# A change to a kernel

A Trainium2 kernel in raw Bass. Each change is traced through the code before it is run; then its result is given, and at the end why.

## The inputs

From the reference program:

~~~python
D_MODEL = 1024
BATCH = 1
SEQ = 2048
DEPTH = 2
DEC_BATCH = 8
DEC_SEQ = 16
PAST_LEN = 128
CHUNK = 64
N_PAST_CHUNKS = 8
PAST_BAND = N_PAST_CHUNKS * CHUNK
BAND = (N_PAST_CHUNKS + 1) * CHUNK
MIX_WIDTH = 3 * D_MODEL // 4
X_WIDTH = D_MODEL // 4
D_INNER = MIX_WIDTH + X_WIDTH
HD_A = 64
H_A = MIX_WIDTH // HD_A
REL_CLIP = 128
DK_B = 128
DV_B = 128
H_B = MIX_WIDTH // DK_B
H_X = 4
HD_X = X_WIDTH // H_X
N_MEM = 256
N_MIXERS = 2
N_A = (DEPTH + 1) // 2
N_B = DEPTH // 2
D_PROJ = 3 * MIX_WIDTH + X_WIDTH + D_INNER
EPS = 1e-6
NEG = -1e30
F32 = jnp.float32
kernel_name = 'hybrid_streaming_encoder_step'
_drawn_inputs = setup_inputs
def setup_inputs(seed: int = 0) -> dict:
    key = jax.random.key(seed)
    ks = jax.random.split(key, 18)
    band_len = min(PAST_BAND, PAST_LEN)
    def nrm(k, shape, s=1.0):
        return s * jax.random.normal(k, shape, F32)
    return {
        'x_prompt': nrm(ks[0], (BATCH, SEQ, D_MODEL)),
        'x_sample': nrm(ks[1], (DEC_BATCH, DEC_SEQ, D_MODEL)),
        'cache_a_k': nrm(ks[2], (N_A, DEC_BATCH, band_len, H_A, HD_A)),
        'cache_a_v': nrm(ks[3], (N_A, DEC_BATCH, band_len, H_A, HD_A)),
        'state_b': nrm(ks[4], (N_B, DEC_BATCH, H_B, DK_B, DV_B), 0.3),
        'cache_mem_k': nrm(ks[5], (DEPTH, DEC_BATCH, N_MEM, H_X, HD_X)),
        'cache_mem_v': nrm(ks[6], (DEPTH, DEC_BATCH, N_MEM, H_X, HD_X)),
        'mem_prompt': nrm(ks[7], (BATCH, N_MEM, D_MODEL)),
        'ln_g': 1.0 + nrm(ks[8], (DEPTH, D_MODEL), 0.02),
        'w_in': nrm(ks[9], (DEPTH, D_MODEL, D_PROJ), D_MODEL ** -0.5),
        'w_out': nrm(ks[10], (DEPTH, D_INNER, D_MODEL), D_INNER ** -0.5),
        'rel_bias_table': nrm(ks[11], (N_A, H_A, 2 * REL_CLIP + 1), 0.5),
        'lower_bounds': nrm(ks[12], (N_B, MIX_WIDTH)),
        'hgrn_norm_g': 1.0 + nrm(ks[13], (N_B, MIX_WIDTH), 0.02),
        'mem_norm_g': 1.0 + nrm(ks[14], (DEPTH, D_MODEL), 0.02),
        'w_mem_kv': nrm(ks[15], (DEPTH, D_MODEL, 2 * X_WIDTH), D_MODEL ** -0.5),
        'final_g': 1.0 + nrm(ks[16], (D_MODEL,), 0.02),
    }
def setup_inputs(seed=0):
    import zlib
    import numpy as np
    out = dict(_drawn_inputs(seed))
    spreads = {}
    factors = {'hgrn_norm_g': 6.024, 'mem_norm_g': 2.773, 'final_g': 2.858}
    for name, (base, spread) in spreads.items():
        noise = np.random.default_rng([zlib.crc32(name.encode()), seed]).standard_normal(out[name].shape)
        drawn = base * np.exp(spread * noise) if base else spread * noise
        out[name] = __import__('jax').numpy.asarray(drawn.astype(out[name].dtype))
    for name, factor in factors.items():
        out[name] = (out[name] * factor).astype(out[name].dtype)
    return out
~~~

## The kernel

This version passes the check below. Parts that the changes do not touch are left out, as marked.

~~~python
from contextlib import ExitStack
import concourse.bass as bass
from concourse import mybir
F32 = mybir.dt.float32
F32R = mybir.dt.float32r
U32 = mybir.dt.uint32
ALU = mybir.AluOpType
ACT = mybir.ActivationFunctionType
AX_X = mybir.AxisListType.X
P = 128
D = 1024
KD = D // P
# ... lines 13 to 16 left out
SB, SL = 8, 16
MIX = 768
MG = MIX // P
# ... lines 20 to 23 left out
NG = (3 * MIX + XW + D) // P
# ... lines 25 to 32 left out
PASSES, TERMS, WPAIRS = NT // 4, 7, NG // 2
STEPS = TERMS * WPAIRS
ORDER = [0, 1, 2] + list(range(GG // 2, NG // 2)) + list(range(3, GG // 2))
def place(step):
    p, r = divmod(step, STEPS)
# ... lines 38 to 70 left out
class Semaphores:
    def __init__(self, nc, software):
        self.nc, self.held, self.ctx, self._software = nc, [], ExitStack(), software
    def __enter__(self):
        return self
    def __call__(self, name):
        self.held.append(self.ctx.enter_context(self.nc.semaphore(name)))
        return self.held[-1]
    def software(self, name):
        return self._software.enter_context(self.nc.semaphore(name))
# ... lines 81 to 95 left out
        self.sem, self.loads = sem(name), []
# ... lines 97 to 101 left out
class Keep:
# ... lines 103 to 106 left out
    def borrow(self, sb_in):
        with ExitStack() as shadow:
            self.wkv = [sb_in(shadow)(f"bg_wkvb{i}", [P, 2, 2 * XW]) for i in (2, 3)]
# ... lines 110 to 112 left out
class Early:
    COUNT, TILES = 5, [TS, 0, 1, 2, 3]
    def __init__(self, nc, sem, sb_far, small, w_in, neg_half):
        x4 = sb_far("np_x4", [P, 4, D])
        self.x = [sb_far("np_xs", [P, D])[:]] + [x4[:, i] for i in range(4)]
# ... lines 118 to 120 left out
        self.junk = sb_far("np_junk", [P, D], mybir.dt.bfloat16)
# ... lines 122 to 130 left out
    def mean(self, nc, dve, t):
        dve.wait_ge(self.s_sq, t + 1)
        nc.vector.tensor_scalar(self.ms[:, t:t + 1], self.ss[:, t:t + 1], 1.0 / D, EPS, ALU.mult, ALU.add).then_inc(self.s_ms, 1)
# ... lines 134 to 144 left out
class Opening:
    RING = 5
    SWIDE = 2 * P + P
    def __init__(self, sem, sb, far):
        sb("pb_hold0", [P, (KD - 1) * D])
# ... lines 150 to 152 left out
        sb("pb_hold1", [P, (KD - 1) * D + MG * self.RING * P])
        self.vring = sb("pb_v", [P, self.RING, MIX])
# ... lines 155 to 159 left out
        self.HELD = self.RING * MIX + 2 * KD * P + MG * P + 2 * P + MG * P + KD * P
# ... lines 161 to 177 left out
    def load(self, sp, v, l, n):
# ... lines 179 to 182 left out
        def part(src, g, i):
            return src[:, SB * i:SB * (i + 1), g * P:(g + 1) * P]
        for at, to, src, done in ((0, self.raw[0], part(mk, 0, 0), self.s_raw[0]), (1, self.raw[1], part(mk, 0, 1), self.s_raw[0]),
# ... lines 186 to 188 left out
                                  (6, self.vspare[:, 2], part(mv, 1, 0), self.s_val[1]),
                                  (7, self.q[:], cols(GQ, MG), self.s_ldq), (8, self.xq[:], cols(GX, 2), self.s_ldq),
                                  (9, self.vT[:], cols(GV, MG), self.s_ldv),
                                  (10, self.gate[:, 0:2], cols(GG + MG, 2), self.s_ldg),
                                  (11, self.gate[:, 2:KD], cols(GG, MG), self.s_ldg),
                                  (12, self.k2, ak[:, :, 0:P], self.s_raw[2]), (13, self.v2, av[:, :, 0:P], self.s_val[2])):
# ... lines 195 to 201 stand in the diff
        self.qm = {m: sb(f"sm_q{m}", [P, MIX])[:] for m in (1, 2, 4, 8)}
# ... lines 203 to 210 stand in the diff
        self.qm[16], self.km[16] = (far(f"sm_{n}16", [P, MIX])[:] for n in "qk")
        self.qm[0], self.km[0], self.km[1], self.tm[1] = self.q, self.k, self.k, self.f
        self.s_ld, self.s_li, self.s_lx, self.s_lvals = (sem(f"sm_{n}") for n in ("ld", "li", "lx", "lvals"))
        self.s_lk = [sem(f"sm_lk{i}") for i in range(2)]
# ... lines 215 to 220 stand in the diff
        dve.wait_ge(self.s_ld, 48)
        nc.vector.tensor_tensor(self.qm[1], self.q, self.f, ALU.mult).then_inc(self.s_q1, 1)
    def step(self, nc, dve, i):
        m, two = 1 << (i - 1), self.two
        if i == 1:
            dve.wait_ge(self.s_q1, 1)
# ... lines 227 to 229 left out
        n = MIX // (2 * m)
# ... lines 231 to 245 left out
class Halves:
# ... lines 247 to 254 left out
    def slot(self, i, sb, shadowed):
        n, l = HALF + (SHALF if i < TERMS else 0), self.l
        self.hi[i] = sb(f"x{l}_hi{i}", [P, 4, n], F32R)
        with ExitStack() as shadow:
            self.sum[i] = shadowed(shadow)(f"x{l}_sum{i}", [P, 4, n])
        self.lo[i] = sb(f"x{l}_lo{i}", [P, 4, n], F32R)
    def raws(self, sb, shadowed):
        l = self.l
        with ExitStack() as shadow:
            self.raw0 = {(r, h): shadowed(shadow)(f"x{l}_raw0{r}{h}", [P, 4, HALF + SHALF]) for r in range(2) for h in range(2)}
# ... lines 265 to 295 left out
class Terms:
# ... lines 297 to 300 left out
    def __init__(self, sem, l, w_in, tsum):
# ... lines 302 to 307 left out
        self.s_dve, self.s_pool, self.s_hi, self.s_lo, self.s_mm, self.s_free = (
# ... lines 309 to 311 left out
    def raws(self, buf, ahead):
        self.raw.append(buf)
        self.first.append(ahead)
        ahead.loads = [(buf[:], self.pairs[ORDER[len(self.raw) - 1]])]
    def term(self, j, sb, shadowed):
        l = self.l
        self.hi[j] = sb(f"pj{l}_wh{j}", [P, 4, P], F32R)
        with ExitStack() as shadow:
            self.sum[j] = shadowed(shadow)(f"pj{l}_wt{j}", [P, 4, P])
# ... lines 321 to 337 left out
    def freed(self, eng, step):
        old = step - TERMS
        if 0 <= old < self.whole:
            eng.wait_ge(self.s_mm, old + 1)
# ... lines 342 to 368 left out
    def high(self, nc, act, step):
        p, c, j = place(step)
        wait(act, self.s_mm, step - TERMS + 1)
# ... lines 372 to 385 left out
class Room:
# ... lines 387 to 390 left out
    def more(self, l, sb):
        self.out.append(sb(f"pj{l}_out2", [P, 2, self.WIDE]))
# ... lines 393 to 397 left out
        self.eng, self.sem, self.n = eng, sem, 0
# ... lines 399 to 402 left out
def hybrid_encoder(nc, x_prompt, x_sample, cache_a_k, cache_a_v, state_b, cache_mem_k, cache_mem_v, mem_prompt,
                   ln_g, w_in, w_out, rel_bias_table, lower_bounds, hgrn_norm_g, mem_norm_g, w_mem_kv, final_g,
                   y_prompt, y_sample, a_k_prompt, a_v_prompt, b_state_prompt, mem_k_prompt, mem_v_prompt,
                   a_k_sample, a_v_sample, b_state_sample):
    top = ExitStack()
    with top, nc.allow_non_contiguous_dma(reason="channel vectors onto partitions, and the small bias table"):
        def dram(name, shape):
            return nc.dram_tensor(name, shape, F32, kind="Internal").ap()
        def sb_in(ctx):
            return lambda name, shape, dt=F32: ctx.enter_context(nc.sbuf_tensor(name, shape, dt))
        def sb_far_in(ctx):
            return lambda name, shape, dt=F32: ctx.enter_context(nc.sbuf_tensor(name, shape, dt, side="right"))
        def ps_in(ctx):
            return lambda name, shape, dt=F32: ctx.enter_context(nc.psum_tensor(name, shape, dt))
        software = top.enter_context(ExitStack())
        sb = sb_in(top)
        proj = dram("proj", (NG, P, NTOK))
        kgate = dram("kgate", (MG, P, NTOK))
        x_mid = dram("x_mid", (NT + 1, P, D))
# ... lines 422 to 431 left out
        seqmask = sb("seqmask", [P, SB])
# ... lines 433 to 440 left out
        band = ExitStack()
        sem_band = band.enter_context(Semaphores(nc, software))
        with ExitStack() as ctx:
            with Semaphores(nc, software) as sem:
                sb0 = sb_in(ctx)
                with ExitStack() as shadow:
                    opening = Opening(sem_band, sb_in(shadow), sb_far_in(shadow))
                with ExitStack() as shadow:
                    keep = Keep(sem, sb_in(shadow))
# ... lines 450 to 463 left out
        with Semaphores(nc, software) as sem3, ExitStack() as memory:
            with ExitStack() as outer:
                with Semaphores(nc, software) as sem1:
                    with ExitStack() as shadow:
                        early = Early(nc, sem1, sb_far_in(shadow), small, w_in, neg_half)
# ... lines 469 to 471 left out
                    with ExitStack() as shadow:
                        samp = Sample(sem2, sb_in(shadow), sb_far_in(shadow))
                    with ExitStack() as ctx:
# ... lines 475 to 480 left out
                        nat1 = far1("pj1_nat1", [P, D])
                        far1("pj1_wraw0_held", [P, KD, 2 * P])
                        far1("np_junk_held", [P, D], mybir.dt.bfloat16)
                        room.junk = early.junk
                        x.raws(sb1, sb_in)
                        room.nat = [sb1("pj1_nat0", [P, D]), nat1]
# ... lines 487 to 494 left out
                        for i in (1, 2, 0, 4, 5, 6):
                            x.slot(i, sb1, sb_in)
                        sb1("pj1_shift1", [P, 16])
                        for j in range(1, TERMS):
                            w.term(j, sb1, sb_in)
                        room.sums(1, sb1)
                        room.more(1, sb1)
                        project(nc, 1, sem1, ps_in, locals(), x, w, lambda t: x_mid[t], proj, None, room, early, samp, None)
                woh = sb_in(memory)("woh1", [P, KD, D], F32R)
                with ExitStack() as shadow:
                    wor = sb_in(shadow)("wor1", [P, KD, D])
                wol = sb_in(memory)("wol1", [P, KD, D], F32R)
                o_s = sb_far_in(memory)("o_s1", [P, D])
                ahead = Next(sem3, sb_in(memory))
                sample_mix(nc, sem2, sb_in, sb_far_in, ps_in, locals(), o_s, woh, wol, wor, samp, ahead)
            prompt_hgrn(nc, 1, sem3, sb_in, ps_in, locals(), o_s, woh, wol, wor, ahead)
def begin(nc, sem, sb_in, ps_in, v, x, w, x_of, keep):
    ident, g_ln, g_mem, g_hgrn, lb, lb1 = (v[n] for n in ("ident", "g_ln", "g_mem", "g_hgrn", "lb", "lb1"))
    neg_half, seqmask, mem_kT, mem_v, ext_row = (v[n] for n in ("neg_half", "seqmask", "mem_kT", "mem_v", "ext_row"))
    extv, kv, s_row, s_out = keep.extv, keep.kv, keep.s_row, keep.s_out
# ... lines 515 to 538 left out
    with ExitStack() as ctx:
        sb, ps = sb_in(ctx), ps_in(ctx)
        gall = sb("bg_gall", [44, P])
        tab = sb("bg_tab", [HA, 2 * CLIP + 1])
        xt = [sb(f"bg_x{i}", [P, D]) for i in range(RING)]
        sq = sb("bg_sq", [P, D], mybir.dt.bfloat16)
# ... lines 545 to 550 left out
        with nc.Block() as block:
# ... lines 552 to 644 left out
            def _(pool):
# ... lines 646 to 651 left out
                link(nc.gpsimd.affine_select(out=seqmask[:], in_=seqmask[:], compare_op=ALU.is_ge, fill=0.0,
                                             base=0, pattern=[[-SL, SB]], channel_multiplier=1))
                link(nc.gpsimd.affine_select(out=seqmask[:], in_=seqmask[:], compare_op=ALU.is_ge, fill=0.0,
                                             base=SL - 1, pattern=[[SL, SB]], channel_multiplier=-1))
# ... lines 656 to 659 left out
            def _(dve):
                link = Chain(dve, c_dve)
                def mean(s):
                    dve.wait_ge(s_sq, s + 1)
                    nc.vector.tensor_scalar(ms[:, s:s + 1], ss[:, s:s + 1], 1.0 / D, EPS, ALU.mult, ALU.add).then_inc(s_ms, 1)
# ... lines 665 to 778 left out
def project(nc, l, sem, ps_in, v, x, w, x_of, proj, keep, room, early, samp, opening):
    ident, g_ln, neg_half = v["ident"], v["g_ln"], v["neg_half"]
    ALL, TILES = PASSES * STEPS, 4 * (PASSES - 1)
    s_cp, s_cb, s_sig, s_post = (sem(f"pj{l}_{n}") for n in ("cp", "cb", "sig", "post"))
    s_mm = w.s_mm
    s_st = samp.s_store if l else opening.s_st
    s_st2 = samp.s_store2 if l else None
# ... lines 786 to 818 left out
    with ExitStack() as ctx:
        ps = ps_in(ctx)
        if room is None:
            room, sb = Room(), v["sb_in"](ctx)
            with ExitStack() as shadow:
                room.last = v["sb_in"](shadow)(f"pj{l}_sig_last", [P, 2, room.WIDE])
            room.nat = [sb(f"pj{l}_nat{i}", [P, D]) for i in range(2)]
            room.outs(l, sb)
            room.junk = sb(f"pj{l}_junk", [P, D], mybir.dt.bfloat16)
# ... lines 828 to 852 left out
        else:
            last = PASSES * WPAIRS - 1
            samp.stores = [stored(max(q for q in range(last + 1) if q % NOUT == i)) for i in range(NOUT)]
            samp.stores2 = [gates_stored(last + 1, b) for b in range(2)]
        with nc.Block() as block:
            @block.sync
            def _(sp):
# ... lines 860 to 876 left out
                def load_sample(c, j):
                    tok = slice(SEQ, NTOK)
                    if (c, j) == (1, 2):
# ... lines 880 to 885 left out
                        sp.wait_ge(s_mm, STEPS * (PASSES - 1))
                    for at, buf, src, s_in in (((1, 2), samp.q, proj[GQ:GQ + MG, :, tok], samp.s_ld),
                                               ((1, 5), samp.f, proj[GK:GK + MG, :, tok], samp.s_ld),
                                               ((2, 2), samp.k, v["kgate"][:, :, tok], samp.s_ld),
                                               ((2, 5), samp.iT, proj[GV:GV + MG, :, tok], samp.s_li),
                                               ((3, 2), samp.xq[:].rearrange("p g n -> p (g n)"), proj[GX:GX + 2, :, tok], samp.s_lx)):
                        if (c, j) == at:
                            sp.dma_start(buf.rearrange("p (h n) -> p h n", n=P), src.rearrange("g p n -> p g n")).then_inc(s_in, 16)
                    if 3 < c < 8 and j in (2, 5):
                        i = 2 * (c - 4) + j // 4
                        mk = v["cache_mem_k"][l].rearrange("b (t p) h d -> p (b t) (h d)", p=P)
                        sp.dma_start(samp.raw[:, 2 * i:2 * i + 2], mk[:, 2 * i:2 * i + 2]).then_inc(samp.s_lk[i // 4], 16)
                def load_band(c, j):
                    if (c, j) == (2, 2):
# ... lines 900 to 902 left out
                        sp.wait_ge(s_mm, STEPS * (PASSES - 1))
# ... lines 904 to 919 left out
                for t in range(ALL + 2 * TERMS):
                    step = t - 1 + TERMS
                    if t >= 1 and STEPS <= step < ALL and not kept(step):
                        w.fetch(sp, step)
                    step = t - 3 + TERMS
                    if t >= 3 and step < STEPS:
                        w.keep(sp, step)
                    if t >= 9 and (t - 9) % TERMS == 0 and pair(t - 9) < PASSES * WPAIRS and not each(pair(t - 9)):
                        store(pair(t - 9))
                    if t >= LATER and (t - LATER) % TERMS == 0 and pair(t - LATER) < PASSES * WPAIRS and each(pair(t - LATER)):
# ... lines 930 to 935 stand in the diff
            def _(pool):
                def load_raw(c):
                    pool.wait_ge(w.s_dve, len(w.ON_DVE) * (c - 1))
                    pool.wait_ge(w.s_pool, len(w.ON_POOL) * (c - 1))
                    if TERMS * (c - 2) < w.whole:
                        pool.wait_ge(w.s_mm, TERMS * (c - 2) + 5)
                    else:
# ... lines 943 to 955 left out
                for t in range(ALL):
                    step = t - 1 + TERMS
                    if t >= 1 and step < STEPS and step % TERMS in w.ON_POOL:
# ... lines 959 to 975 left out
            def _(act):
                def copy(step):
                    q, j = divmod(step, TERMS)
                    n = x.width(q // WPAIRS)
                    act.wait_ge(s_mm, step + 1)
# ... lines 981 to 1029 left out
                for t in range(ALL + 2 * TERMS):
                    if l == 0 and STEPS <= t < STEPS + TERMS * HA and t % TERMS == 2:
                        keep.widen(act, v["ext"], v["ext_row"], (t - STEPS) // TERMS)
                    if t >= 1 and t - 1 < ALL and (t - 1) % TERMS in (0, 1, 3):
# ... lines 1034 to 1037 left out
                    if t >= 2 and w.whole <= step < STEPS:
                        w.high(nc, act, step)
                    step = t - 3 + TERMS
                    if STEPS <= step < ALL and not kept(step):
# ... lines 1042 to 1047 left out
                    if p < PASSES - 1:
# ... lines 1049 to 1056 left out
                        for at, term in ((2, 2), (3, 3), (4, 4), (5, 5), (6, 6)):
                            if (c, j) == (WPAIRS - 1, at):
                                act.wait_ge(s_mm, STEPS * (p + 1) - TERMS + term - 1)
                                x.high(nc, act, p + 1, term)
                    if l and p == PASSES - 1 and j == 5 and 6 <= c < 6 + samp.STEPS:
                        samp.carry(nc, act, c - 5)
            @block.vector
            def _(dve):
                def combine(step):
                    q, j = divmod(step, TERMS)
                    n = x.width(q // WPAIRS)
                    dve.wait_ge(s_mm, step + 1)
# ... lines 1069 to 1106 left out
                def first_low(t):
                    if LOWS[t] in x.SUMS:
                        dve.wait_ge(s_mm, t)
# ... lines 1110 to 1132 left out
                for t in range(ALL + 2 * TERMS):
                    if t >= 1 and t - 1 < ALL and (t - 1) % TERMS in (2, 3, 4, 6):
# ... lines 1135 to 1138 left out
                    if t >= 1 and step < STEPS and step % TERMS in w.ON_DVE:
                        w.add(nc, dve, step)
                    step = t - 5 + TERMS
                    if t >= 5 and w.whole <= step < STEPS:
# ... lines 1143 to 1146 left out
                    if STEPS <= step < ALL and not kept(step):
# ... lines 1148 to 1153 left out
                    if p < PASSES - 1:
                        i = 4 * p + c // 2
                        if c in (1, 3, 5, 7) and j == 3:
                            dve.wait_ge(s_sq, i + 1)
                            nc.vector.tensor_scalar(ms[:, i:i + 1], ss[:, i:i + 1], 1.0 / D, EPS, ALU.mult, ALU.add).then_inc(s_ms, 1)
# ... lines 1159 to 1176 left out
                    if l and p == PASSES - 1 and (c, j) == (5, 5):
                        samp.product(nc, dve)
                    if l and p == PASSES - 1 and j == 5 and 6 <= c < 6 + samp.STEPS:
                        samp.step(nc, dve, c - 5)
            @block.tensor
            def _(pe):
# ... lines 1183 to 1209 left out
                for step in range(ALL):
# ... lines 1211 to 1228 left out
                    if step < w.whole:
# ... lines 1230 to 1232 left out
                        ins.then_inc(s_mm, 1)
# ... lines 1234 to 1241 left out
                    ins.then_inc(s_mm, 1)
# ... lines 1243 to 1247 left out
class Next:
    MASKED, BLK = 6, P // 4
    ROWS, LATE_ROWS = (0, 1, 2, 3, 6, 7, 4, 5), (6, 7)
    def __init__(self, sem, sb):
        self.s_out, self.s_wl = sem("sm_out"), sem("hg_wl")
        self.q, self.f, self.k = (sb(f"hg_{n}", [P, MIX]) for n in ("q", "f", "k"))
# ... lines 1254 to 1256 left out
        self.masks = sb("hg_masks", [P, self.MASKED, P])
        self.own = sb("hg_own", [P, self.MASKED, self.BLK])
# ... lines 1259 to 1272 left out
        sp.dma_start(self.gate[:, 3:KD:4], self.cols(proj, GG + MG, 2, t)).then_inc(self.s_ldg, 16)
def sample_mix(nc, sem, sb_in, sb_far_in, ps_in, v, o_s, woh, wol, wor, samp, ahead):
    ident, proj, seqmask, neg_half = v["ident"], v["proj"], v["seqmask"], v["neg_half"]
    l, LEVELS, QUADS, QR, H3 = 1, 5, 4, 32, MG // 2
    ROWS, PLAIN_ROWS = Next.ROWS, (4, 5)
    EARLY, ON_ACT = (0, 1), (2, 3)
# ... lines 1279 to 1286 stand in the diff
    s_qz, s_kz, s_o, s_kv, s_dec, s_dep, s_new = (sem(f"sm_{n}") for n in ("qz", "kz", "o", "kv", "dec", "dep", "new"))
    s_sq, s_ms, s_rs, s_rx, s_wh, s_wl, s_wlp = (sem(f"sm_{n}") for n in ("sq", "ms", "rs", "rx", "wh", "wl", "wlp"))
    with ExitStack() as ctx:
        sb, ps = sb_in(ctx), ps_in(ctx)
        q, k, iT, qm, km, tm = samp.q, samp.k, samp.iT, samp.qm, samp.km, samp.tm
        far = sb_far_in(ctx)
        kT = [far("sm_kT1", [P, 2, SB * P])]
        far("sm_pad2", [P, D])
        far("sm_steps_held", [P, 3 * MIX + MIX * 15 // 16])
# ... lines 1296 to 1303 stand in the diff
        offs = sb("sm_offs", [P, 512])
        pt = [sb(f"sm_pt{u}", [P, 512]) for u in range(HX)]
        mn, tot, rx = (sb(f"sm_{n}", [P, HX]) for n in ("mn", "tot", "rx"))
        qz = [sb(f"sm_qz{i}", [P, SB * P]) for i in range(2)]
        seen = sb("sm_se", [P, HX, 512])
        se = [seen[:, u] for u in range(HX)]
        vals = sb("sm_vals", [P, 2 * SB, XW])
        kT.insert(0, sb("sm_kT0", [P, 2, SB * P]))
        wraw = [wor[:, k] for k in ROWS]
# ... lines 1313 to 1324 left out
        def gain(k):
            return v["g_hgrn"][:, k:k + 1] if k < MG else 1.0
        with nc.Block() as block:
            @block.sync
            def _(sp):
                for i in range(3):
                    sp.wait_ge(samp.s_store[i], samp.stores[i])
# ... lines 1332 to 1343 stand in the diff
                ahead.load_values(sp, proj, 0)
                ahead.load_queries(sp, proj, 0)
                for h in range(MG):
                    sp.wait_ge(s_new, h + 1)
                    sp.dma_start(v["b_state_sample"][0, :, h].rearrange("b k v -> k b v"), st[:, :, h]).then_inc(s_out, 16)
            @block.gpsimd
            def _(pool):
# ... lines 1351 to 1369 left out
                for i in range(LEVELS, Next.MASKED):
# ... lines 1371 to 1374 left out
                link(nc.gpsimd.tensor_tensor(ahead.own[:], masks[:, :, 0:Next.BLK], masks[:, :, Next.BLK:2 * Next.BLK], ALU.add))
                for b in (2, 3):
                    link(nc.gpsimd.tensor_tensor(ahead.own[:], ahead.own[:], masks[:, :, b * Next.BLK:(b + 1) * Next.BLK], ALU.add))
                def weights_low(r):
                    pool.wait_ge(s_wh, r + 1)
                    nc.gpsimd.tensor_tensor(wol[:, ROWS[r]], wraw[r], woh[:, ROWS[r]].bitcast(F32), ALU.subtract).then_inc(s_wlp, 1)
# ... lines 1381 to 1387 left out
            def _(pe):
# ... lines 1389 to 1419 left out
                def scores(u):
                    if u == 0:
                        pe.wait_ge(s_lx, 16)
                        pe.wait_ge(s_ke, SB)
# ... lines 1424 to 1439 left out
                def values(u):
# ... lines 1441 to 1443 left out
                    col = MIX + u * HD
# ... lines 1445 to 1450 left out
                def output(h):
# ... lines 1452 to 1456 left out
                    pe.wait_ge(s_ls[h], 16)
                    nc.tensor.matmul(OB[:, hs], am[:, hs], inat[:, hs], start=True, stop=False)
                    for b in (0, 2, 4, 6, 1, 3, 5, 7):
                        rows = slice(QR * (b // 2), QR * (b // 2 + 1))
                        at = b * P + QR * (b // 2)
                        ins = nc.tensor.matmul(OB[rows, hs], qz[h % 2][:, at:at + QR], st[:, b, h], start=False,
                                               stop=(b % 2 == 1))
                    ins.then_inc(s_o, 1)
                def sums(h):
# ... lines 1466 to 1470 left out
                    for b in range(SB):
                        rows = slice(QR * (b // 2), QR * (b // 2 + 1))
                        ins = nc.tensor.matmul(sums_of(h)[:, b // 2, b % 2 * P:(b % 2 + 1) * P], kz[h % 2][rows, b % 2],
# ... lines 1474 to 1490 left out
                for b in range(4, SB):
# ... lines 1492 to 1518 left out
            def _(dve):
# ... lines 1520 to 1533 left out
                def spread_queries(h):
                    wait(dve, s_o, h - 1)
                    nc.vector.tensor_copy(bass.AP(qz[h % 2][:].tensor, 0, [[SB * P, P], [P + SL, SB], [1, SL]]),
                                          qm[16][:, h * P:(h + 1) * P].rearrange("p (b n) -> p b n", n=SL)).then_inc(s_qz, 1)
                def spread_keys(h):
                    wait(dve, s_kv, h - 1)
                    nc.vector.tensor_tensor(kz[h % 2][:], knat[:, h * P:(h + 1) * P].unsqueeze(1).to_broadcast([P, 2, P]),
                                            ind[:].unsqueeze(2).to_broadcast([P, 2, P]), ALU.mult).then_inc(s_kz, 1)
                def decay_early(h):
                    dve.wait_ge(s_o, h + 1)
                    nc.vector.tensor_tensor(st[:, :, h], st[:, :, h], tm[16][:, h * SB:(h + 1) * SB].unsqueeze(2).to_broadcast([P, SB, P]),
                                            ALU.mult).then_inc(s_dep, 1)
                def update(h):
                    dve.wait_ge(s_kv, h + 1)
                    if h < 4:
# ... lines 1549 to 1552 left out
                        mine = st[:, :, h].rearrange("p (qd two) n -> p qd two n", two=2)
# ... lines 1554 to 1557 left out
                    for b in range(SB):
                        ins = nc.vector.scalar_tensor_tensor(out=st[:, b, h], in0=st[:, b, h], scalar=tm[16][:, h * SB + b:h * SB + b + 1],
# ... lines 1560 to 1562 left out
                def weights_low(r):
                    k = ROWS[r]
                    dve.wait_ge(s_wh, r + 1)
                    nc.vector.scalar_tensor_tensor(out=wol[:, k], in0=wraw[r], scalar=gain(k), in1=woh[:, k].bitcast(F32),
# ... lines 1567 to 1607 left out
                nc.vector.tensor_tensor(o_s[:, MIX:D].rearrange("p (h d) -> p h d", d=HD),
                                        OB[:, MIX:D].rearrange("p (h d) -> p h d", d=HD),
# ... lines 1610 to 1617 left out
            def _(act):
# ... lines 1619 to 1632 left out
                def decay(h):
                    act.wait_ge(s_o, h + 1)
                    for b in range(SB):
                        ins = nc.scalar.activation(st[:, b, h], st[:, b, h], ACT.Copy, scale=tm[16][:, h * SB + b:h * SB + b + 1])
# ... lines 1637 to 1643 left out
                def weights_high(r):
                    k = ROWS[r]
                    act.wait_ge(s_lw[r], 16)
                    act.wait_ge(s_sc, HX)
                    nc.scalar.activation(woh[:, k], wraw[r], ACT.Copy, scale=gain(k)).then_inc(s_wh, 1)
                six_copy(inat, s_ti, s_ia)
                six_copy(knat, s_tk, s_ka)
                for b in range(SB):
# ... lines 1652 to 1671 left out
def prompt_band(nc, l, sem, sb_in, sb_far_in, ps_in, v, early, opening):
    ident, proj, mem_kT, mem_v, seqmask = (v[n] for n in ("ident", "proj", "mem_kT", "mem_v", "seqmask"))
    PAIRS, RING, LOW = KD, Opening.RING, 3
    TILES = NT + 1
# ... lines 1676 to 1694 left out
    with ExitStack() as ctx:
        sb, ps = sb_in(ctx), ps_in(ctx)
        with ExitStack() as over:
            wraw = sb_in(over)("pb_wraw", [P, KD, D])
        wol = sb("pb_wol", [P, KD, D], F32R)
        yh1 = sb("pb_yh1", [P, KD, P], F32R)
        with ExitStack() as over:
            y1 = sb_in(over)("pb_y1", [P, KD, P])
        yl1 = sb("pb_yl1", [P, KD, P], F32R)
        with ExitStack() as over:
            sb_in(over)("pb_woh_held", [P, 4, D])
            wspare = sb_in(over)("pb_kT1", [P, 4, 512])
        woh = sb("pb_woh", [P, KD, D], F32R)
# ... lines 1708 to 1715 left out
        xt = [sb(f"pb_x{i}", [P, D]) for i in range(2)]
# ... lines 1717 to 1725 left out
        with ExitStack() as over:
# ... lines 1727 to 1788 left out
        with nc.Block() as block:
            @block.sync
            def _(sp):
# ... lines 1792 to 1809 left out
                def cached(bufs, src, g, s_in):
                    n = 2 * SB // len(bufs) if len(bufs) == 2 else SB
# ... lines 1812 to 1825 left out
                def load_weights(k):
                    sp.dma_start(wraw[:, k], v["w_out"][l, k * P:(k + 1) * P]).then_inc(s_w[k], 16)
# ... lines 1828 to 1840 left out
                cached(VALS[1][1:], mv[:, SB:2 * SB], group_of(0, 1) - MG, s_val[1])
# ... lines 1842 to 2181 left out
            def _(dve):
                def low_min(u, h):
# ... lines 2184 to 2192 left out
                    elif T == 0:
                        if p == XP and h == 0:
                            dve.wait_ge(s_sb, 32 * SB)
# ... lines 2196 to 2229 left out
                def values_high(T):
# ... lines 2231 to 2233 left out
                    nc.vector.tensor_copy(vring[:, T % RING, 384:MIX], (TP if T < 2 else SC[1])[:, 512:896]).then_inc(s_vd, 1)
                def keys_out_high(n, dst):
                    dve.wait_ge(s_tk, n + 1)
                    nc.vector.tensor_copy(dst[:, 384:MIX], TP[:, 512:896]).then_inc(s_tkd, 1)
                def weights_low(i):
                    k = FIRST[i]
                    dve.wait_ge(s_wh, i + 1)
                    nc.vector.tensor_tensor(wol[:, k], wraw[:, k], woh[:, k].bitcast(F32), ALU.subtract
# ... lines 2242 to 2333 left out
            def _(act):
# ... lines 2335 to 2368 left out
                def weights_high(i):
                    k = FIRST[i]
                    act.wait_ge(s_w[k], 16)
                    nc.scalar.copy(woh[:, k], wraw[:, k]).then_inc(s_wh, 1)
# ... lines 2373 to 2429 left out
def prompt_hgrn(nc, l, sem, sb_in, ps_in, v, o_s, woh, wol, wor, ahead):
    ident, proj, mem_kT, mem_v, neg_half = (v[n] for n in ("ident", "proj", "mem_kT", "mem_v", "neg_half"))
    LEVELS, MASKED, STEPS, CHUNKS, LATE, BLK = 8, Next.MASKED, 7, 2 * KD, 11, Next.BLK
# ... lines 2433 to 2438 left out
    s_q1, s_st, s_ca, s_lv, s_cp, s_c6, s_c7, s_full, s_low = (
        sem(f"hg_{n}") for n in ("q1", "st", "ca", "lv", "cp", "c6", "c7", "full", "low"))
    s_tv, s_ia, s_id, s_kn, s_kna, s_knd, s_kv, s_state = (
        sem(f"hg_{n}") for n in ("tv", "ia", "id", "kn", "kna", "knd", "kv", "state"))
# ... lines 2443 to 2447 left out
    with ExitStack() as ctx:
        sb, ps = sb_in(ctx), ps_in(ctx)
        q, f, k, tT, gt, xq, masks = ahead.q, ahead.f, ahead.k, ahead.vT, ahead.gate, ahead.xq, ahead.own
        qm = {m: sb(f"hg_q{m}", [P, MIX]) for m in (1, 2, 4, 8, 16, 32, 64, 128)}
        km = {m: sb(f"hg_k{m}", [P, MIX]) for m in (2, 4, 8, 16, 32, 64, 128)}
        tm = {m: sb(f"hg_t{m}", [P, MIX // m]) for m in (2, 4, 8, 16, 32, 64, 128)}
        qm[0], km[0], km[1], tm[1] = q, k, k, f
        am = sb("hg_a", [P, MIX])
        near = sb("hg_near", [P, MG * BLK])
        inat = [sb(f"hg_inat{i}", [P, MIX]) for i in range(2)]
        knat = sb("hg_knat", [P, 2, 512])
        st = sb("hg_state", [P, MIX])
        xt = [sb(f"hg_x{i}", [P, D]) for i in range(2)]
# ... lines 2461 to 2464 left out
        o = sb("hg_o", [P, MIX])
        junk = sb("hg_junk", [P, D], mybir.dt.bfloat16)
# ... lines 2467 to 2471 left out
        fg = sb("hg_fg", [P, D])
# ... lines 2473 to 2490 left out
        for t in range(NT + 1):
            for what in (order_of(t) if t < NT else [("kv", 0), ("kv", 1)]):
                place_of[t, what] = len(owner)
                owner.append((t, what))
# ... lines 2495 to 2498 left out
        def blocks(a):
            return a.rearrange("p (h n) -> p h n", n=BLK)
        with nc.Block() as block:
            @block.sync
            def _(sp):
# ... lines 2504 to 2509 left out
                def load_tile(t):
                    sp.wait_ge(s_lv, LEVELS * (t - 1) + 2)
                    sp.wait_ge(s_st, STEPS * (t - 1) + 1)
                    sp.wait_ge(s_ca, STEPS * (t - 1) + 1)
# ... lines 2514 to 2520 left out
                sp.dma_start(fg[:], bass.AP(v["final_g"].tensor, 0, [[0, P], [1, D]])).then_inc(s_ldf, 16)
# ... lines 2522 to 2538 left out
            def _(pool):
# ... lines 2540 to 2542 left out
                link(nc.gpsimd.memset(st[:], 0.0))
# ... lines 2544 to 2580 left out
                pool.dma_start(v["b_state_prompt"][0, 0].rearrange("h k v -> k h v"), three(st[:])).then_inc(s_stx[1], 16)
# ... lines 2582 to 2588 left out
            def _(pe):
                def claim(t, what):
                    n = place_of[t, what]
                    if n >= 3:
# ... lines 2593 to 2599 left out
                        elif before < MASKED:
                            pe.wait_ge(s_cp, MASKED * t0 + before + 1)
                        else:
                            pe.wait_ge(s_c6 if before == MASKED else s_c7, t0 + 1)
                    return SC[n % 3]
                def level(t, i):
# ... lines 2606 to 2610 left out
                    else:
                        pe.wait_ge(s_st, STEPS * t + i - 1)
                        pe.wait_ge(s_ca, STEPS * t + i - 1)
                    sc = claim(t, i)
                    for h in range(MG):
                        if i < MASKED:
                            for b in range(4):
                                own = slice(h * P + b * BLK, h * P + (b + 1) * BLK)
                                ins = nc.tensor.matmul(sc[b * BLK:(b + 1) * BLK, h * BLK:(h + 1) * BLK], km[m][:, own], qm[m][:, own],
                                                       start=True, stop=True)
                        elif i == MASKED:
                            for b in (0, 2):
                                left, right = (slice(h * P + (b + r) * BLK, h * P + (b + r + 1) * BLK) for r in range(2))
                                ins = nc.tensor.matmul(sc[b * BLK:(b + 1) * BLK, h * BLK:(h + 1) * BLK], km[m][:, left], qm[m][:, right],
                                                       start=True, stop=True)
                        else:
                            for b in range(2):
                                left = slice(h * P + b * BLK, h * P + (b + 1) * BLK)
                                ins = nc.tensor.matmul(sc[b * BLK:(b + 1) * BLK, h * 2 * BLK:(h + 1) * 2 * BLK], km[m][:, left],
                                                       qm[m][:, h * P + 2 * BLK:(h + 1) * P], start=True, stop=True)
# ... lines 2631 to 2699 left out
                def turn_keys(t):
                    pe.wait_ge(s_st, STEPS * t + STEPS)
                    pe.wait_ge(s_ca, STEPS * t + STEPS)
# ... lines 2703 to 2710 left out
                def outputs(t, c):
# ... lines 2712 to 2720 left out
                    for h, hs, at in heads_of(c):
                        nc.tensor.matmul(OB[c][:, at], am[:, hs], inat[t % 2][:, hs], start=True, stop=False)
                        ins = nc.tensor.matmul(OB[c][:, at], qm[128][:, hs], st[:, hs], start=False, stop=True)
# ... lines 2724 to 2730 left out
                for t in range(NT):
# ... lines 2732 to 2757 left out
                    if t == 0:
                        pe.wait_ge(ahead.s_wl, len(Next.LATE_ROWS))
# ... lines 2760 to 2780 left out
            def _(dve):
# ... lines 2782 to 2791 left out
                def state(t, c):
                    dve.wait_ge(s_kv, 2 * t + c + 1)
                    for h, hs, at in heads_of(c):
                        ins = nc.vector.scalar_tensor_tensor(out=st[:, hs], in0=st[:, hs], scalar=tm[128][:, h:h + 1],
# ... lines 2796 to 2824 left out
                def final_mean(job):
                    at = job % 2
                    dve.wait_ge(s_fsq, job + 1)
                    nc.vector.tensor_scalar(fm[:, at:at + 1], fs[:, at:at + 1], 1.0 / D, EPS, ALU.mult, ALU.add).then_inc(s_fms, 1)
# ... lines 2829 to 2837 left out
                def step(t, i):
                    m = 1 << (i - 1)
                    if i == 1:
                        dve.wait_ge(s_q1, t + 1)
                        wait(dve, s_ca, STEPS * t)
                    else:
                        dve.wait_ge(s_st, STEPS * t + i - 1)
                        dve.wait_ge(s_ca, STEPS * t + i - 1)
                    n = MIX // (2 * m)
# ... lines 2847 to 2852 left out
                def place(t, i):
                    dve.wait_ge(s_lv, LEVELS * t + i + 1)
                    if i:
                        dve.wait_ge(s_cp, MASKED * t + i)
# ... lines 2857 to 2859 left out
                    nc.vector.copy_predicated(blocks(near[:]), masks[:, i:i + 1].bitcast(U32).to_broadcast([P, MG, BLK]),
                                              blocks(SC[bank(t, i)][:, 0:MG * BLK])).then_inc(s_cp, 1)
                def copy_near(t):
                    dve.wait_ge(s_cp, MASKED * (t + 1))
                    for b in range(2, 4):
                        rows = slice(b * BLK, (b + 1) * BLK)
# ... lines 2866 to 2949 left out
            def _(act):
                def carry(t, i):
# ... lines 2952 to 2954 left out
                    else:
                        act.wait_ge(s_st, STEPS * t + i - 1)
                        act.wait_ge(s_ca, STEPS * t + i - 1)
                    nc.scalar.copy(two(qm[2 * m], m)[:, :, 0], two(qm[m], m)[:, :, 0])
                    nc.scalar.copy(two(km[2 * m], m)[:, :, 1], two(km[m], m)[:, :, 1]).then_inc(s_ca, 1)
                def values(t):
                    act.wait_ge(s_tv, t + 1)
                    nc.scalar.copy(inat[t % 2][:, 0:384], TP[:, 0:384]).then_inc(s_ia, 1)
                    nc.scalar.copy(inat[t % 2][:, 384:MIX], TP[:, 512:896]).then_inc(s_id, 1)
# ... lines 2964 to 2984 left out
                def copy_half(t):
                    act.wait_ge(s_lv, LEVELS * t + MASKED + 1)
# ... lines 2987 to 2991 left out
                def copy_far(t):
                    act.wait_ge(s_lv, LEVELS * (t + 1))
                    nc.scalar.copy(three(am[0:2 * BLK])[:, :, 2 * BLK:P],
                                   SC[bank(t, LEVELS - 1)][0:2 * BLK, 0:MG * 2 * BLK].rearrange("p (h n) -> p h n", h=MG)).then_inc(s_c7, 1)
                def copy_near(t):
                    act.wait_ge(s_cp, MASKED * (t + 1))
# ... lines 2998 to 3048 left out
def kernel(**inputs):
# ... lines 3050 to 3055 left out
    for name in _INS:
        a = _np.ascontiguousarray(inputs[name])
        arrays[f"in_{name}_dram"] = a
        args.append(nc.dram_tensor(f"in_{name}_dram", a.shape, _mybir.dt.from_np(a.dtype), kind="ExternalInput").ap())
    for i, shape in enumerate(_OUTS):
        args.append(nc.dram_tensor(f"out_{i}_dram", shape, F32, kind="ExternalOutput").ap())
# ... lines 3062 to 3064 left out
~~~

## The check

Each version is built for the chip and then run in the instruction-level simulator with its race detector on. The run must end, and the outputs must be finite and agree with the reference within bounds. A version can fail by a data race, a semaphore race, a deadlock, NaN or inf, wrong values, a read of memory that it has not written, or a refusal by the build. The simulator fills memory that was never written with NaN and refuses most reads of bytes that still belong to an earlier tile.

## Change 1, to the kernel above

~~~diff
--- before.py
+++ after.py
@@ -195,7 +195,7 @@
             if n == at:
                 sp.dma_start(to, src).then_inc(done, 16)
 class Sample:
-    STEPS = 4
+    STEPS, HEADS_AHEAD, ROWS_AHEAD = 4, 4, ()
     def __init__(self, sem, sb, far):
         self.ins = sb("sm_in", [P, 4, MIX])
         self.q, self.f, self.k, self.iT = (self.ins[:, i] for i in range(4))
@@ -203,8 +203,10 @@
         self.km = {m: sb(f"sm_k{m}", [P, MIX])[:] for m in (2, 4)}
         self.xq = sb("sm_xq", [P, 2, P])
         sb("sm_pad0", [P, 256])
-        sb("sm_hold", [P, 2 * KD * 512])
+        self.wor = sb("sm_wor", [P, KD, D])
         self.raw = sb("sm_raw", [P, 2 * SB, XW])
+        sb("sm_hold", [P, 2 * P + Next.MASKED * (P + Next.BLK) + 3 * MIX + 2 * P])
+        self.state = sb("sm_state", [P, SB, MG, P])
         far("sm_pad1", [P, 4 * D])
         self.km[8] = far("sm_k8", [P, MIX])[:]
         self.tm = {m: far(f"sm_t{m}", [P, MIX // m])[:] for m in (2, 4, 8, 16)}
@@ -215,6 +217,13 @@
         self.s_q1, self.s_st, self.s_ca = (sem(f"sm_{n}") for n in ("q1", "st", "ca"))
         self.s_store = [sem(f"pj1_st{i}") for i in range(3)]
         self.s_store2 = [sem(f"pj1_stg{i}") for i in range(2)]
+        self.s_ls = [sem(f"sm_ls{h}") for h in range(MG)]
+        self.s_lw = [sem(f"sm_lw{r}") for r in range(KD)]
+    def load_state(self, sp, v, h):
+        sp.dma_start(self.state[:, :, h], v["state_b"][0, :, h].rearrange("b k v -> k b v")).then_inc(self.s_ls[h], 16)
+    def load_row(self, sp, v, r):
+        k = Next.ROWS[r]
+        sp.dma_start(self.wor[:, k], v["w_out"][1, k * P:(k + 1) * P]).then_inc(self.s_lw[r], 16)
     def two(self, a, width):
         return a.rearrange("p (n two m) -> p n two m", two=2, m=width)
     def product(self, nc, dve):
@@ -930,6 +939,13 @@
                         store(pair(t - LATER))
                     if l and place(t)[0] == PASSES - 1:
                         load_sample(*place(t)[1:])
+                    if l and t == ALL:
+                        sp.wait_ge(s_mm, ALL - 6)
+                        for r in samp.ROWS_AHEAD:
+                            samp.load_row(sp, v, r)
+                        sp.wait_ge(s_mm, ALL - 3)
+                        for h in range(samp.HEADS_AHEAD):
+                            samp.load_state(sp, v, h)
                     if not l and place(t)[0] == PASSES - 1:
                         load_band(*place(t)[1:])
             @block.gpsimd
@@ -1279,8 +1295,7 @@
     s_out, s_offs = ahead.s_out, sem("sm_offs")
     s_ld, s_li, s_lx, s_lvals, s_lk = samp.s_ld, samp.s_li, samp.s_lx, samp.s_lvals, samp.s_lk
     s_q1, s_st, s_ca = samp.s_q1, samp.s_st, samp.s_ca
-    s_ls = [sem(f"sm_ls{h}") for h in range(MG)]
-    s_lw = [sem(f"sm_lw{r}") for r in range(KD)]
+    s_ls, s_lw = samp.s_ls, samp.s_lw
     c_pool, c_dve, s_lv, s_cp = (sem(f"sm_{n}") for n in ("cpool", "cdve", "lv", "cp"))
     s_ti, s_ia, s_tk, s_ka, s_kt, s_ke = (sem(f"sm_{n}") for n in ("ti", "ia", "tk", "ka", "kt", "ke"))
     s_sc, s_mn, s_exp, s_xt, s_xp, s_pv = (sem(f"sm_{n}") for n in ("sc", "mn", "exp", "xt", "xp", "pv"))
@@ -1296,8 +1311,10 @@
         raw, xq = samp.raw, samp.xq
         am, inat, knat = (sb(f"sm_{n}", [P, MIX]) for n in ("a", "inat", "knat"))
         masks = ahead.masks
-        st = sb("sm_state", [P, SB, MG, P])
-        kz = [sb(f"sm_kz{i}", [P, 2, P]) for i in range(2)]
+        kz = [sb("sm_kz0", [P, 2, P])]
+        st = samp.state
+        sb("sm_state_held", [P, SB, MG, P])
+        kz.append(sb("sm_kz1", [P, 2, P]))
         junk = sb("sm_junk", [P, P])
         ssq, ms, rs = (sb(f"sm_{n}", [P, MG]) for n in ("ssq", "ms", "rs"))
         ind, par = (sb(f"sm_{n}", [P, 2]) for n in ("ind", "par"))
@@ -1332,12 +1349,11 @@
                 for i in range(2):
                     sp.wait_ge(samp.s_store2[i], samp.stores2[i])
                 sp.dma_start(vals[:], v["cache_mem_v"][l].rearrange("b (t p) h d -> p (b t) (h d)", p=P)).then_inc(s_lvals, 16)
-                for h in range(MG):
-                    sp.dma_start(st[:, :, h], v["state_b"][0, :, h].rearrange("b k v -> k b v")).then_inc(s_ls[h], 16)
-                def load_row(r):
-                    sp.dma_start(wraw[r], v["w_out"][l, ROWS[r] * P:(ROWS[r] + 1) * P]).then_inc(s_lw[r], 16)
+                for h in range(samp.HEADS_AHEAD, MG):
+                    samp.load_state(sp, v, h)
                 for r in range(KD):
-                    load_row(r)
+                    if r not in samp.ROWS_AHEAD:
+                        samp.load_row(sp, v, r)
                 sp.wait_ge(s_ke, SB)
                 ahead.load_gate(sp, proj, TS)
                 ahead.load_tile(sp, proj, v["kgate"], 0)
~~~

### Trace

1. The hunks in order.
- `Sample` gains `HEADS_AHEAD = 4` and `ROWS_AHEAD = ()`.
- `sm_hold` becomes `self.wor`. After `raw` come a new `sm_hold` and `self.state`.
- `Sample` now creates `s_ls` (6) and `s_lw` (8), with `load_state` and `load_row`.
- `project`'s sync queue, at `t == ALL`, waits on `s_mm` twice and issues four state loads.
- `sample_mix` takes the semaphores from `samp`.
- `kz` is split around `sm_state_held`, and `st` becomes `samp.state`.
- The sync block of `sample_mix` loads heads 4 and 5 and all the rows.

2. Is `sm_wor` where `wor1` is? In fp32 elements, `sm_in` is 4*768 = 3072, the four `sm_q` are 3072, `sm_k2` and `sm_k4` are 1536, `sm_xq` is 256 and `sm_pad0` is 256. The sum is 8192, which is the size of `woh1` ([P, 8, 1024]). `sm_wor` is 8*1024 = 8192, the size of the old hold (2*8*512). So `raw` stays at 16384. `wor1` follows `woh1`, also at 8192 if both stacks start from one base. Lines 469 to 471 are not printed, but the samp shadow and `memory` are laid out to that sum. `load_row` therefore writes the bytes that `wraw = [wor[:, k] for k in ROWS]` reads. The row index is the same: `k = Next.ROWS[r]` on both sides, with `s_lw[r]`.

3. Is `samp.state` where `sm_state_held` is? In `Sample`, `raw` runs from 16384 to 20480. The hold is 256 + 6*(128+32) + 2304 + 256 = 3776, so state starts at 24256 and ends at 24256 + 8*6*128 = 30400. In `sample_mix`, `woh1` and `wol1` end at 16384. `Next` adds q, f and k (2304), then the tiles of lines 1254 to 1256. With vT at 768, gate at 1024 and xq at 256 it reaches 20736, then masks 768 and own 192 give 21696. `am`, `inat` and `knat` add 2304, making 24000, and `sm_kz0` adds 256, making 24256. The held tile begins exactly there. The three sizes in the unprinted lines are inferred from the uses `ahead.vT`, `ahead.gate` and `ahead.xq`, and from the expression of the hold. No local tile of `sample_mix` then shares bytes with state, which is 6144 long on both sides.

4. Do later tiles move? Before, state was followed by kz0 and kz1. Now kz0, held, kz1 sum to the same 256 + 6144 + 256. `junk` and everything after it keep their addresses. `kz[h % 2]` still finds two entries of [P, 2, P]. The samp shadow grows to 30400 elements. `sample_mix` already reaches past that point in the same stack, and the far side is unchanged, so space is not in question.

5. Names and lifetimes. `Next` and `MG` are module names resolved when the constructor runs. `Sample(sem2, ...)` and `sample_mix(nc, sem2, ...)` use one semaphore set, so the counts survive from block to block. The names `sm_ls{h}` and `sm_lw{r}` are created once, since the old lines went away. Is there room for 14 more live semaphores during layer 1's `project`? They sit in the same `sem2` set that later coexisted with sem3. During `project`, `sem1` is live too, and its full list is not printed, so the sum against the 256 on the core, of which some are reserved, cannot be formed.

6. The early loads. PASSES = 4 and STEPS = 7*14 = 98, so ALL = 392. The loop `range(ALL + 2 * TERMS)` covers t = 0 to 405, so `t == ALL` is met once. `wait_ge(s_mm, 386)` guards no row, as the tuple is empty. `wait_ge(s_mm, 389)` then passes when steps 0 to 388 are complete. The last pair is steps 385 to 391, so terms 0 to 3 are finished and terms 4, 5 and 6 are still reading. The increment is on the matmul itself, and the Trainium skill (the PSUM page) states that such an increment fires on completion. Matmuls complete in program order.

7. Which project tiles lie in 24256 to 30400? The loads reach b = 7, head 3, so up to 24256 + 7*768 + 512 = 30144. The slots are placed in the order `(1, 2, 0, 4, 5, 6)`, each hi plus lo. With HALF 256 and SHALF 64 that is 2*4*320 = 2560. Slots 4, 5 and 6 span 7680 and are dead once terms 0 to 3 are done. The target would fit if slot 4 starts between 22464 and 24256. Its start depends on lines 475 to 480 and 487 to 494, which are left out. The wait value 389 and the move of `kz0` to raise state by 256 agree with such a start of slot 4, but the printed lines do not prove it.

8. Could other engines touch those slots? The high and low halves of x are written before the matmuls that read them. The printed `x.high` calls lie under `if p < PASSES - 1`, so none comes in the last pass. The `s_mm` wait orders those writes through the matmul. The term weights `w.term(j)` for j from 1 come after all six slots and the shift tile, above 30144 for such a start; the place of term 0 is not printed. The early loads also precede the `s_store` waits; if the output buffer of pair 55 lay in this range, its store would race. `room.more` is placed last, after the sums; the place of `room.outs` for layer 1 is not printed.

9. Can the new wait stall the sync queue for ever? Ordinary stores go out at t = 7q + 9, so pair 54 goes at t = 387, before the wait. Pair 55 goes at t = 394, after it. PE must reach step 388 without that store. It needs PSUM banks freed by copies, and those for pair 54 need output buffers of pair 52 or earlier. The delayed stores use LATER, which is not printed. For pair 52, the last delayed one, the issue is at 364 + LATER, at or before 392 for LATER up to 28. All weights for steps below ALL were fetched at t < ALL. No cycle is visible.

10. Consumers of the state. `output(h)` has `pe.wait_ge(s_ls[h], 16)`. Each semaphore receives one load: heads 0 to 3 in `project`, heads 4 and 5 in `range(4, 6)`. Exactly 16 arrives on each, the full count. DVE `decay_early` and ACT `decay` wait for `s_o`, which follows PE's wait. The state stores wait for `s_new`. Rows: all eight are loaded, since none is in the empty tuple, and ACT waits for `s_lw[r]`. The source `state_b` is an input, so its bytes are valid early. The access pattern `"b k v -> k b v"` keeps partitions in dim 0.

11. Weighing. Sizes, semaphore counts and row indices close. The riskiest access is the write of state heads 0 to 3 while terms 4 to 6 still run, guarded by `sp.wait_ge(s_mm, ALL - 3)`. It holds if those bytes lie under slots 4, 5 and 6, as the layout strongly suggests. The forecast is a pass; if it fails, a data race on a slot or an output buffer would be met first.

Verdict before the run: it passes the check (chance of passing: 77 in 100).

### Result

The version read memory that it had not written, or went out of bounds.

~~~text
RuntimeError: Attempt to read data for sbuf tensor wor1 (id: 253) accessed memory that's potentially conflicting with
  - sm_wor (line 421, 
~~~

## Trying a fix

The message refuses a read through `wor1` (id 253) because its bytes conflict with `sm_wor`; line 421 stands beside `sm_wor`, and the text is cut after it. Step 2 showed equal addresses, but equal addresses are not enough here. The changed `samp.load_row` writes `self.wor[:, k]`, so the eight loaded rows belong to `sm_wor`. `weights_high(r)` waits for `s_lw[r]` and then reads `wraw[r]`, which is still `wor[:, k]` of `wor1`. The old `load_row` wrote `wraw[r]` itself. A repair must give writer and readers one tensor. `wor` is also handed to `prompt_hgrn`, whose left-out lines likely read late rows from it. Binding it once in `hybrid_encoder` therefore covers both callees, while changing only `wraw` would not. The state already uses `samp.state` on both sides.

~~~diff
--- before.py
+++ after.py
@@ -511,6 +511,5 @@
                         project(nc, 1, sem1, ps_in, locals(), x, w, lambda t: x_mid[t], proj, None, room, early, samp, None)
                 woh = sb_in(memory)("woh1", [P, KD, D], F32R)
-                with ExitStack() as shadow:
-                    wor = sb_in(shadow)("wor1", [P, KD, D])
+                wor = samp.wor
                 wol = sb_in(memory)("wol1", [P, KD, D], F32R)
                 o_s = sb_far_in(memory)("o_s1", [P, D])
~~~

The rows are now loaded and read as `sm_wor`, with the same row index and semaphore. `wor1` was released before `wol1` took its place, so removing it moves no tile. The in-place split into `wol1` stays aligned if `sm_wor` sits at 8192, as step 2 counts. The remaining risk is a race that this error hid, from the early state loads over project slots or an output buffer, whose places are partly unprinted. A pass is more likely. Chance of passing: 85 in 100.

The patched version passed the check.

The run confirms that reading the rows through `samp.wor` satisfies the check; the patched version was not run on a chip. By the printed sizes and a common base, the accesses hit the same bytes in the same order as before, so the patch only quiets the check. It gives up no overlap and no part of the change. The late-row reads in `prompt_hgrn` were a guess at left-out lines, so it is not shown that changing only `wraw` would have failed.

## Why change 1 failed

The rule comes from the check's own statement: most reads of bytes that still belong to an earlier tile are refused, and by the message this one is, so the rows must here be read through the tensor that the load wrote. Before the change, the removed `load_row` wrote `wraw[r]`, the slice that is also read, so both shared one name.

By the printed sizes and a common base, the address is the same under both names, and `s_lw[r]` orders load and read. The refusal is therefore the checker's only; the failing version was not run on a chip.

The trace in hindsight. Step 2 stopped short. It concluded that `load_row` "therefore writes the bytes that `wraw = [wor[:, k] for k in ROWS]` reads". That holds for the bytes, and the addresses were summed correctly to 8192, but equal addresses were taken as enough. The check's own statement on bytes of an earlier tile was not applied.

The printed code showed the mismatch. The change sets `st = samp.state` and the older line sets `raw, xq = samp.raw, samp.xq`, while `wor` still came from `"wor1"`. Step 3 stopped at addresses too; the state is safe because `st` is the tensor that was loaded. Step 10 counted the row semaphores and left the name unasked. Step 11 then ranked a race on the slots first, and the patched version passed without one.

Step 7 used 256 and 64 for `HALF` and `SHALF` as if they were printed, so its 7680 is an inference. The counts 392, 389, 30144 and the 14 semaphores hold on recount.

To carry over. When a load moves to an earlier owner and writes a new tensor laid over an old one's address, follow every reader back to its allocation. It should use the tensor that the load writes, because this checker tracks the tensor as well as the bytes and refuses most reads through another one.
